# A change to a kernel

A Trainium2 kernel in Tile for eight cores. Each change is traced through the code before it is run; then its result is given, and at the end why.

## The inputs

From the reference program:

~~~python
D_MODEL = 1024
BATCH = 1
SEQ = 256
DEPTH = 2
N_HEADS = 8
N_KV_HEADS = 2
HEAD_DIM = 64
GQA_GROUP = N_HEADS // N_KV_HEADS
WINDOW = 128
ATTN_BLOCK = WINDOW
Q_DIM = N_HEADS * HEAD_DIM
KV_DIM = N_KV_HEADS * HEAD_DIM
N_BUCKETS = 32
MAX_DISTANCE = 128
POOL_WINDOWS = (2, 4, 8, 16)
POOL_GROUPS = 4
POOL_GROUP_DIM = 128
POOL_DIM = POOL_GROUPS * POOL_GROUP_DIM
GMLP_CHUNK = 128
GMLP_GROUPS = 4
GMLP_DIM = 512
GMLP_GROUP_DIM = GMLP_DIM // GMLP_GROUPS
N_BRANCHES = 3
GATE_DIM = N_BRANCHES * D_MODEL
SPLIT_POINTS = (Q_DIM, Q_DIM + KV_DIM, Q_DIM + 2 * KV_DIM, Q_DIM + 2 * KV_DIM + POOL_DIM, Q_DIM + 2 * KV_DIM + POOL_DIM + GMLP_DIM, Q_DIM + 2 * KV_DIM + POOL_DIM + 2 * GMLP_DIM)
IN_DIM = Q_DIM + 2 * KV_DIM + POOL_DIM + 2 * GMLP_DIM + GATE_DIM
PEER_HEADS = 8
N_KEYS = 128
N_EXPERTS = N_KEYS * N_KEYS
PEER_TOPK = 16
PEER_QDIM = 256
PEER_HALF = PEER_QDIM // 2
PEER_BLOCK = 128
EPS = 1e-6
NEG_INF = -1e30
kernel_name = "hybrid_gated_swa_pool_gmlp_peer"
def setup_float32(seed: int = 0) -> dict:
    key = jax.random.key(0)
    ks = jax.random.split(key, 24)
    f32 = jnp.float32
    L, D = DEPTH, D_MODEL
    def nrm(k, shape, scale):
        return jax.random.normal(k, shape, f32) * scale
    return {
        "x": nrm(ks[0], (BATCH, SEQ, D), 1.0),
        "rel_bias": nrm(ks[1], (N_BUCKETS, N_HEADS), 0.5),
        "final_gain": 1.0 + nrm(ks[2], (D,), 0.02),
        "attn_norm_gain": 1.0 + nrm(ks[3], (L, D), 0.02),
        "w_in": nrm(ks[4], (L, D, IN_DIM), D ** -0.5),
        "b_gate": nrm(ks[5], (L, GATE_DIM), 0.02),
        "attn_sinks": nrm(ks[6], (L, N_HEADS), 0.5),
        "w_pool": nrm(ks[7], (L, POOL_GROUPS, POOL_GROUP_DIM, POOL_GROUP_DIM), POOL_GROUP_DIM ** -0.5),
        "pool_scale": 1.0 + nrm(ks[8], (L, POOL_DIM), 0.02),
        "gmlp_v_gain": 1.0 + nrm(ks[9], (L, GMLP_DIM), 0.02),
        "w_spatial": nrm(ks[10], (L, GMLP_GROUPS, GMLP_CHUNK, GMLP_CHUNK), GMLP_CHUNK ** -0.5),
        "b_spatial": 1.0 + nrm(ks[11], (L, GMLP_GROUPS, GMLP_CHUNK), 0.02),
        "w_branch_a": nrm(ks[12], (L, Q_DIM, D), Q_DIM ** -0.5),
        "w_branch_b": nrm(ks[13], (L, POOL_DIM, D), POOL_DIM ** -0.5),
        "w_branch_c": nrm(ks[14], (L, GMLP_DIM, D), GMLP_DIM ** -0.5),
        "w_out": nrm(ks[15], (L, D, D), D ** -0.5),
        "ffn_norm_gain": 1.0 + nrm(ks[16], (L, D), 0.02),
        "peer_w_query": nrm(ks[17], (L, D, PEER_HEADS * PEER_QDIM), D ** -0.5),
        "peer_sub_keys1": nrm(ks[18], (L, N_KEYS, PEER_HALF), PEER_HALF ** -0.5),
        "peer_sub_keys2": nrm(ks[19], (L, N_KEYS, PEER_HALF), PEER_HALF ** -0.5),
        "peer_expert_u": nrm(ks[20], (L, N_EXPERTS, D), D ** -0.5),
        "peer_expert_v": nrm(ks[21], (L, N_EXPERTS, D), PEER_HEADS ** -0.5),
    }
def setup_float32(seed=0):
    import zlib
    import numpy as np
    out = dict(_drawn_inputs(seed))
    spreads = {}
    factors = {'final_gain': 2.777,
     'b_gate': 2.976,
     'attn_sinks': 4.851,
     'gmlp_v_gain': 3.179,
     'b_spatial': 2.674}
    for name, (base, spread) in spreads.items():
        noise = np.random.default_rng([zlib.crc32(name.encode()), seed]).standard_normal(out[name].shape)
        drawn = base * np.exp(spread * noise) if base else spread * noise
        out[name] = __import__('jax').numpy.asarray(drawn.astype(out[name].dtype))
    for name, factor in factors.items():
        out[name] = (out[name] * factor).astype(out[name].dtype)
    return out
def setup_inputs():
    return {k: jnp.asarray(v).astype(jnp.bfloat16) for k, v in setup_float32(0).items()}
~~~

## The kernel

This version passes the check below. Parts that the changes do not touch are left out, as marked.

~~~python
import math
import numpy as np
import ml_dtypes
import concourse.bass as bass
from concourse import mybir
BF = mybir.dt.bfloat16
F32 = mybir.dt.float32
U32 = mybir.dt.uint32
ALU = mybir.AluOpType
ACT = mybir.ActivationFunctionType
X = mybir.AxisListType.X
G8 = [list(range(8))]
AB = ("core_a", "core_b")
# ... lines 14 to 20 stand in the diff
        "attn_norm_gain": (None, ABH),
        "ffn_norm_gain": (None, ABH),
        "final_gain": (ABH,),
# ... lines 24 to 66 left out
def kernel(tc, ins, outs):
    nc = tc.nc
    V, S, P, T = nc.vector, nc.scalar, nc.gpsimd, nc.tensor
    out = outs[0]
    ET = mybir.EngineType
    pid = nc.sync.partition_id()
    sg, skv = nc.sync.snap(pid // 2), nc.sync.snap(pid // 4)
    vpid = V.partition_id()
    vn, vkv = V.snap(vpid % 2), V.snap(vpid // 4)
    band_d = nc.inline_tensor(_band_table(), name="band_tab")
# ... lines 77 to 80 left out
    with contextlib.ExitStack() as st:
        cp = st.enter_context(tc.sbuf_pool(name="const", bufs=1))
        wp = st.enter_context(tc.sbuf_pool(name="weights", bufs=1))
        up = st.enter_context(tc.sbuf_pool(name="unat", bufs=10))
        vp = st.enter_context(tc.sbuf_pool(name="vexp", bufs=16))
        kp = st.enter_context(tc.sbuf_pool(name="work", bufs=1))
        rp = st.enter_context(tc.sbuf_pool(name="route", bufs=2))
        pp = st.enter_context(tc.psum_pool(name="psum", bufs=1))
        st.enter_context(tc.manual_schedule(engines={ET.PE, ET.Activation, ET.DVE, ET.SP}))
        def mm(name, shape, dt=F32):
            return pp.tile(shape, dt, name=name, tag="mm", bufs=4)
        def tp(name, shape, dt=BF):
            return pp.tile(shape, dt, name=name, tag="tp", bufs=2)
        def acc(name, shape, dt=F32):
            return pp.tile(shape, dt, name=name, tag="acc", bufs=2)
        def coll(*moves):
            with tc.collective(replica_groups=G8, shared_outs=[m[0] for m in moves], sems=len(moves)) as cc:
                incs = [cc.remote_dma_broadcast_einops(d, s, remote_sem=cc.sems[i], **{kind: pat})
                        for i, (d, s, kind, pat) in enumerate(moves)]
                for i in reversed(range(len(moves))):
                    cc.wait_inc(cc.sems[i], incs[i], acquire=[moves[i][0]])
        hist = []
        depth = [100]
        def ld(dst, src, after=None):
            d = nc.sync.dma_start(out=dst, in_=src)
            dep = mybir.DependencyInfo(mybir.DependencyClass.Sync, mybir.DependencyReason.DATA)
            if len(hist) >= depth[0]:
                tc.add_manual_dep(d.ins, hist[-depth[0]], dep, reason="load window")
            if after is not None:
                tc.add_manual_dep(d.ins, after.ins.name, dep, reason="load gate")
            hist.append(d.ins.name)
            return d
        xnat = cp.tile([128, 2, 128], BF, name="xnat")
        ld(xnat[:], ins["x"][0, :, :].rearrange("(a p) d -> p a d", p=128))
        ident = cp.tile([128, 128], BF, name="ident")
        nc.scalar.dma_start(out=ident[:], in_=ident_d[:, :])
        spid = nc.scalar.partition_id()
        gb = cp.tile([128, 5], BF, name="gb")
        nc.scalar.dma_start(out=gb[:, 0:2], in_=ins["attn_norm_gain"][:, :].rearrange("l p -> p l"))
        rb = cp.tile([33, 2], BF, name="rb")
        V.memset(rb[:], NEG)
        dum = cp.tile([128, 1], F32, name="dum")
        V.memset(dum[:], 1.0)
        nc.scalar.dma_start(out=rb[0:32, :], in_=ins["rel_bias"][:, :])
# ... lines 125 to 132 stand in the diff
        V.memset(mh_c[:], -0.5)
        qz = cp.tile([128, 2, 128], BF, name="qz")
        V.memset(qz[:], 0.0)
# ... lines 136 to 138 left out
        e_c = cp.tile([128, 16], F32, name="e_c")
        V.memset(e_c[:], math.e)
        iotaJ = cp.tile([128, 128, 16], BF, name="iotaJ")
        iota16 = cp.tile([128, 16], F32, name="iota16")
        W = [{}, {}]
        def load_attn0(l):
            w = W[l]
            wi = ins["w_in"][l, :, :].rearrange("(k p) c -> p k c", p=128)
            w["kv"] = wp.tile([128, 8, 256], BF, name="w_kv")
            ld(w["kv"][:], wi[:, :, 512:768])
            w["q"] = wp.tile([128, 8, 128], BF, name="w_q")
            ld(w["q"][:], wi[:, :, bass.ds(sg * 128, 128)])
        def load_attn(l, after=None):
            w = W[l]
            wi = ins["w_in"][l, :, :].rearrange("(k p) c -> p k c", p=128)
# ... lines 154 to 163 stand in the diff
            w["wpool"] = wp.tile([128, 128], BF, name="wpool")
            sm(w["wpool"][:], ins["w_pool"][l, 0, :, :])
            w["bs"] = wp.tile([128, 128], BF, name="bs")
            sm(w["bs"][:], ins["b_spatial"][l, 0, :].partition_broadcast(128))
            w["sink"] = wp.tile([128, 2], BF, name="sink")
            sm(w["sink"][:], ins["attn_sinks"][l, :].partition_broadcast(128))
            w["vec"] = wp.tile([128, 5], BF, name="vec")
# ... lines 171 to 181 stand in the diff
                ld(t[:], ins[nm][l, :, :].rearrange("(g p) d -> p g d", p=128))
                w["wb"][b] = t
            w["wo"] = wp.tile([128, 8, 128], BF, name="wo")
            ld(w["wo"][:], ins["w_out"][l, :, :].rearrange("(k p) d -> p k d", p=128))
        def load_q(l):
            w = W[l]
            w["kn"] = wp.tile([128, 2, 128], BF, name="kn")
            ld(w["kn"][:, 0, :], ins["peer_sub_keys1"][l, :, :])
# ... lines 190 to 197 stand in the diff
            W[l]["un"][i] = t
        def load_v(l, i, after=None):
            t = vp.tile([128, 1024], BF, name="vt")
            ld(t[:], ins["peer_expert_v"][l, i * 128:(i + 1) * 128, :], after)
            W[l]["v"][i] = t
        def utr(l, i, eng):
            w = W[l]
            if "ut" not in w:
                w["ut"] = wp.tile([128, 16, 8, 128], BF, name="ut")
            ps = tp("ps_ut", [128, 8, 128])
            for k in range(8):
                T.transpose(ps[:, k, :], w["un"][i][:, k * 128:(k + 1) * 128], ident[:])
            dst = w["ut"][:, i, :, :]
            def evac():
                if eng == "v":
# ... lines 213 to 231 stand in the diff
            V.tensor_copy(kk[:], w["kv"][:, :, bass.ds(vkv * 64, 64)].unsqueeze(2).to_broadcast([128, 8, 2, 64]))
            w["kk"] = kk
        def prep_vz(l):
            w = W[l]
            V.tensor_copy(w["vz"][:, :, 0:64], w["kv"][:, :, bass.ds(vkv * 64 + 128, 64)])
        def prep_small(l):
            w = W[l]
            vf = wp.tile([128, 5], F32, name="vecf")
            V.tensor_scalar(vf[:, 0:2], w["vec"][:, 0:2], 0.5, None, op0=ALU.mult)
            V.tensor_copy(vf[:, 1:2], w["vec"][:, 1:2])
            V.tensor_scalar(vf[:, 2:5], w["vec"][:, 2:5], 0.5, None, op0=ALU.mult)
            w["vecf"] = vf
            sf = wp.tile([128, 2, 2], F32, name="sinkf")
            V.tensor_copy(sf[:, 0, :], w["sink"][:])
            V.tensor_scalar(sf[:, 1, :], w["sink"][:], -1.0, None, op0=ALU.mult)
            w["sinkf"] = sf
            bsf = wp.tile([128, 128], BF, name="bsf")
            V.tensor_scalar(bsf[:], w["bs"][:], 0.5, None, op0=ALU.mult)
            w["bsf"] = bsf
        def prep_spatial(l):
            w = W[l]
            ps = tp("ps_ws", [128, 128])
            T.transpose(ps[:], w["wsn"][:], ident[:])
            wst = wp.tile([128, 128], BF, name="wst")
            S.copy(wst[:], ps[:])
            P.affine_select(out=wst[:], in_=wst[:], compare_op=ALU.is_ge, fill=0.0, base=0,
                            pattern=[[1, 128]], channel_multiplier=-1)
            w["wst"] = wst
        def prep_query(l):
            w = W[l]
            ps = tp("ps_kt", [128, 2, 128])
            for h in range(2):
                T.transpose(ps[:, h, :], w["kn"][:, h, :], ident[:])
            kt = wp.tile([128, 2, 128], BF, name="kt")
            S.copy(kt[:], ps[:])
            w["kt"] = kt
            w["M"] = wp.tile([128, 8, 256], BF, name="M")
        def prep_query_half(l, h):
            w = W[l]
            ps = tp("ps_wqt", [128, 8, 128])
            for k in range(8):
                T.transpose(ps[:, k, :], w["wq"][:, k, h * 128:(h + 1) * 128], ident[:])
            wqt = wp.tile([128, 8, 128], BF, name="wqt", tag="un_wqt")
            if l == 0:
                V.tensor_copy(wqt[:], ps[:])
            else:
                S.copy(wqt[:], ps[:])
            return lambda: prep_query_m(l, h, wqt)
        def prep_query_m(l, h, wqt):
            w = W[l]
            for q4 in range(2):
                p_ = acc("ps_M", [128, 4, 128])
                for k4 in range(4):
                    T.matmul(p_[:, k4, :], wqt[:, q4 * 4 + k4, :], w["kt"][:, h, :], start=True, stop=True)
                dst = w["M"][:, q4 * 4:q4 * 4 + 4, h * 128:(h + 1) * 128]
                if q4 == 0:
                    S.copy(dst, p_[:])
                else:
                    V.tensor_copy(dst, p_[:])
        load_attn0(0)
        xs = cp.tile([128, 256], F32, name="xs")
        ps = tp("ps_x", [128, 256])
        for a in range(2):
            T.transpose(ps[:, a * 128:(a + 1) * 128], xnat[:, a, :], ident[:])
        V.tensor_copy(xs[:], ps[:])
        gall = cp.tile([128, 5], F32, name="gall")
        V.tensor_copy(gall[:, 0:2], gb[:, 0:2])
        def send_begin():
# ... lines 300 to 348 stand in the diff
        P.iota(iota16[:], pattern=[[1, 16]], base=0, channel_multiplier=0, allow_small_or_imprecise_dtypes=True)
        rbx = cp.tile([33, 2, 128], BF, name="rbx")
        V.tensor_copy(rbx[:], rb[:].unsqueeze(2).to_broadcast([33, 2, 128]))
        hexp = kp.tile([128, 2, 512], BF, name="hexp", tag="p2")
# ... lines 353 to 359 stand in the diff
            nc.sync.dma_start(out=scratch[:, :], in_=hexp[:].rearrange("p h m -> p (h m)"))
        def bias_load():
# ... lines 362 to 417 stand in the diff
            ps_s = mm("ps_s", [128, 2, 256])
            if l == 1:
                vz(0)
            for h in range(2):
                T.matmul(ps_s[:, h, :], qz[:, h, :], kT[:], start=True, stop=True)
# ... lines 423 to 469 stand in the diff
            V.reciprocal(rdn[:], dn2[:])
            prn = kp.tile([128, 2, 256], BF, name="prn")
            for h in range(2):
                V.tensor_scalar(prn[:, h, :], pr[:, h, :], rdn[:, h:h + 1], None, op0=ALU.mult)
# ... lines 474 to 479 stand in the diff
                    T.matmul(p_[:], w["g"][:, k, b * 128:(b + 1) * 128], xg[:, k, :], start=(k == 0), stop=(k == 7))
            def gate2(b, p_):
                gs = kp.tile([128, 256], F32, name="gs", bufs=2)
                V.tensor_tensor(gs[:], p_[:], rsb, op=ALU.mult)
# ... lines 484 to 496 stand in the diff
                p_ = tp("ps_pt", [128, 2, 128])
# ... lines 498 to 541 stand in the diff
            gate(0, g0, range(8))
# ... lines 543 to 554 stand in the diff
                ub[b] = t_
            branch(0)
            branch(1)
            branch(2)
            V.tensor_tensor(ub[0], ub[0], ub[1], op=ALU.add)
            mb = kp.tile([128, 256], BF, name="mb")
            V.tensor_tensor(mb[:], ub[0], ub[2], op=ALU.add)
# ... lines 562 to 579 stand in the diff
            for a in range(2):
                p_ = mm("ps_fs", [128, 2, 128])
                for k in range(8):
                    m_ = T.matmul(p_[:].rearrange("p h c -> p (h c)"), xg[:, k, a * 128:(a + 1) * 128], w["M"][:, k, :], start=(k == 0), stop=(k == 7))
                    first_s = first_s or m_
                s_ = rp.tile([128, 2, 128], F32, name="sc")
                S.copy(s_[:], p_[:])
                sc.append(s_)
                if a == 0:
                    dg = stat_dg(rst)
                    ps_b = mm("ps_b", [128, 256])
                    T.matmul(ps_b[:], ones_f[:], dg[:], start=True, stop=True)
# ... lines 592 to 598 stand in the diff
                v16[a] = rp.tile([128, 2, 16], F32, name="v16")
                i16[a] = rp.tile([128, 2, 16], U32, name="i16")
                s2[a] = rp.tile([128, 2, 128], F32, name="s2")
# ... lines 602 to 605 left out
            def top_b(a):
# ... lines 607 to 611 left out
                V.tensor_tensor(cand[:, 0:128].rearrange("p (a b) -> p a b", a=8),
                                v16[a][:, 0, 0:8].unsqueeze(2).to_broadcast([128, 8, 16]),
                                v16[a][:, 1, :].unsqueeze(1).to_broadcast([128, 8, 16]), op=ALU.add)
                V.tensor_scalar(cand[:, 128:136], v16[a][:, 0, 8:16], v16[a][:, 1, 0:1], None, op0=ALU.add)
# ... lines 616 to 618 left out
            def top_c(a):
# ... lines 620 to 628 left out
                V.tensor_scalar(df[:], c16[:], c16[:, 0:1], rst[:, a:a + 1], op0=ALU.subtract, op1=ALU.mult)
                ex = rp.tile([128, 16], F32, name="ex")
                P.tensor_tensor(ex[:], e_c[:], df[:], op=ALU.pow)
# ... lines 632 to 636 left out
                V.scalar_tensor_tensor(ab[:, 0, :], p16[:], -120.0, ai[:, 0, :], op0=ALU.add, op1=ALU.max)
# ... lines 638 to 642 left out
                sm = rp.tile([128, 1], F32, name="sm")
# ... lines 644 to 651 left out
            def share(a):
                ps_r = tp("ps_r", [16, 3, 128])
                for j in range(3):
                    T.transpose(ps_r[:, j, :], R[a][:, j, :], ident[:])
                Rt = rp.tile([16, 3, 128], BF, name="Rt")
                S.copy(Rt[:], ps_r[:])
                Ra[a] = rp.tile([128, 3, 128], BF, name="Ra")
                coll((Ra[a][:], Rt[:], "repeat", "R p a t -> S (R p) a t"))
            def onehot(a, part=None):
                if part == 1:
                    return onehot2(a)
                Ro = oh[a] = rp.tile([128, 3, 16], BF, name="Ro")
                V.tensor_copy(Ro[:], Ra[a][:, :, bass.ds(vpid * 16, 16)])
                ohI = oh[a, 0] = kp.tile([128, 128, 16], BF, name="ohI", tag="p3")
                V.tensor_tensor(ohI[:], Ro[:, 0, :].unsqueeze(1).to_broadcast([128, 128, 16]), iotaJ[:], op=ALU.is_equal)
                if part is None:
                    onehot2(a)
# ... lines 669 to 674 left out
            def gmat(a):
                ohJ, gI = oh[a]
                Gs = kp.tile([128, 128, 16], BF, name="Gs")
                for q4 in range(4):
                    p_ = mm("ps_G", [128, 4, 128])
                    for t4 in range(4):
                        t_ = q4 * 4 + t4
                        T.matmul(p_[:, t4, :], ohJ[:, :, t_], gI[:, :, t_], start=True, stop=True)
                    dst = Gs[:, :, q4 * 4:q4 * 4 + 4].rearrange("p i t -> p t i")
                    if a == 1 and q4 % 2:
                        V.tensor_copy(dst, p_[:])
                    else:
                        S.copy(dst, p_[:])
                Gr[a] = kp.tile([128, 8, 256], BF, name="Gr", tag="gB" if a else "gA")
                coll((Gr[a][:], Gs[:].rearrange("p (S i) t -> p S (i t)", S=8), "rearrange", "R p S f -> S p R f"))
            ge = kp.tile([128, 16, 256], BF, name="ge")
            def coefs(a, i0, i1):
                g_ = ge[:, i0:i1, a * 128:(a + 1) * 128].rearrange("p i (r t) -> p r i t", r=8)
                V.tensor_tensor(g_, g_, Gr[a][:].rearrange("p r (i t) -> p r i t", i=16)[:, :, i0:i1, :], op=ALU.mult)
            def outmm(a, q, d4s):
                o_, n_ = ((0, 4), (4, 2), (6, 2))[q]
                if d4s[0] == 0:
                    ps2[a, q] = acc("ps_out", [128, n_, 128])
                p_ = ps2[a, q]
                for d4 in d4s:
                    d = o_ + d4
                    for i in range(16):
                        T.matmul(p_[:, d4, :], w["v"][i][:, d * 128:(d + 1) * 128], ge[:, i, a * 128:(a + 1) * 128], start=(i == 0), stop=(i == 15))
            def outev(a, q):
# ... lines 704 to 706 left out
                S.copy(ps2[a][:, o_:o_ + n_, :], ps2[a, q][:])
                if q == 2:
                    Prs[a] = kp.tile([128, 8, 128], BF, name="Pr", tag="p3" if a else "p1")
                    coll((Prs[a][:], ps2[a][:], "rearrange", "R p S t -> S p R t"))
            def psum_x(a):
# ... lines 712 to 721 stand in the diff
                        T.matmul(p_[:, i2, :], w["ut"][:, 2 * j + i2, k, :], hT[:, k, :], start=(k == 0), stop=(k == 7))
                S.activation(ge[:, 2 * j:2 * j + 2, :], p_[:], ACT.Gelu_apprx_tanh)
            top_a(0)
            hT = kp.tile([128, 8, 256], BF, name="hT", tag="p1")
            for k4 in range(2):
                V.tensor_tensor(hT[:, k4 * 4:k4 * 4 + 4, :], xg[:, k4 * 4:k4 * 4 + 4, :], rsh[:].unsqueeze(1).to_broadcast([128, 4, 256]), op=ALU.mult)
            top_b(0)
            act(0)
            act(1)
            top_c(0)
            act(2)
# ... lines 733 to 739 stand in the diff
            act(3)
            act(4)
            onehot(0)
# ... lines 743 to 765 stand in the diff
            outev(0, 0)
            outmm(0, 1, (0, 1))
            outmm(0, 2, (0, 1))
            coefs(1, 0, 16)
            qm = None
            if l == 0:
                prep_query(1)
                qm = prep_query_half(1, 0)
            outev(0, 1)
            outev(0, 2)
            if l == 0:
                prep_attn(1)
                prep_vz(1)
                prep_small(1)
# ... lines 780 to 792 stand in the diff
            outev(1, 2)
# ... lines 794 to 805 stand in the diff
~~~

## The check

Each version is built for the chip and then run in the instruction-level simulator with its race detector on. The run must end, and the outputs must be finite and agree with the reference within bounds. A version can fail by a data race, a semaphore race, a deadlock, NaN or inf, wrong values, a read of memory that it has not written, or a refusal by the build. The simulator fills memory that was never written with NaN and refuses most reads of bytes that still belong to an earlier tile. Tile gives a tile its slot at its first write; tiles of one tag take their slots in the order in which the code first writes them, while other ready work may be reordered; a deadlock over slots is found when the kernel is built.

## Change 1, to the kernel above

~~~diff
--- before.py
+++ after.py
@@ -14,7 +14,7 @@
 ABH = ("core_a", "core_b", "hbm")
 EPS = 1e-6
 NEG = -1e30
-NU = 10
+NU = 9
 def input_shard_spec():
     return {
         "x": (None, None, ABH),
@@ -125,8 +125,9 @@
         buck = cp.tile([33, 512], BF, name="buck")
         nc.scalar.dma_start(out=buck[:], in_=buck_d[bass.ds(spid % 2, 1), :, :].rearrange("o b m -> b (o m)"))
         band = cp.tile([128, 2, 128], BF, name="band")
-        ones_b = cp.tile([128, 128], BF, name="ones_b")
-        V.memset(ones_b[:], 1.0)
+        xsg = cp.tile([128, 256], F32, name="xsg")
+        ones_b = cp.tile([128, 1], BF, name="ones_b")
+        V.memset(ones_b[:], 1.0 / 1024)
         ones_f = cp.tile([128, 128], F32, name="ones_f")
         V.memset(ones_f[:], 1.0)
         mh_c = cp.tile([128, 2], F32, name="mh_c")
@@ -154,10 +155,10 @@
             for nm, base in (("gv", 1792), ("gu", 1280)):
                 w[nm] = wp.tile([128, 8, 128], BF, name="w_" + nm)
                 ld(w[nm][:], wi[:, :, bass.ds(sg * 128 + base, 128)], after)
+                if l == 0 and nm == "gv":
+                    bias_store()
             w["vz"] = wp.tile([128, 8, 192], BF, name="w_vz")
             ld(w["vz"][:, :, 64:192], wi[:, :, bass.ds(sg * 128 + 768, 128)])
-            if l == 0:
-                bias_store()
             sm = (lambda o, i: nc.sync.dma_start(out=o, in_=i))
             w["wsn"] = wp.tile([128, 128], BF, name="wsn")
             sm(w["wsn"][:], ins["w_spatial"][l, 0, :, :])
@@ -171,11 +172,15 @@
             sm(w["vec"][:, 0:1], ins["gmlp_v_gain"][l, :].rearrange("(p o) -> p o", o=1))
             sm(w["vec"][:, 1:2], ins["pool_scale"][l, :].rearrange("(p o) -> p o", o=1))
             sm(w["vec"][:, 2:5], ins["b_gate"][l, :].rearrange("(b r) -> r b", b=3)[bass.ds(pid * 128, 128), :])
+            if l == 0:
+                sm(band[:], band_d[bass.ds(pid, 1), :, :, :].rearrange("o c s t -> s (o c) t"))
+                bias_load()
             w["g"] = wp.tile([128, 8, 384], BF, name="w_g")
             for b in (1, 2, 0):
                 ld(w["g"][:, :, b * 128:(b + 1) * 128], wi[:, :, bass.ds(pid * 128 + 2304 + 1024 * b, 128)])
-                if l == 0 and b == 1:
-                    bias_load()
+            if l == 0:
+                start_u(0)
+                topup(0, 4)
             w["wb"] = [None] * 3
             for b, nm in ((1, "w_branch_b"), (2, "w_branch_c"), (0, "w_branch_a")):
                 t = wp.tile([128, 4, 128], BF, name=nm)
@@ -190,8 +195,13 @@
             ld(w["kn"][:, 1, :], ins["peer_sub_keys2"][l, :, :])
             w["wq"] = wp.tile([128, 8, 256], BF, name="wq")
             ld(w["wq"][:], ins["peer_w_query"][l, :, :].rearrange("(k p) c -> p k c", p=128))
-            w["un"] = [None] * 16
-            w["v"] = [None] * 16
+        def start_u(l):
+            W[l]["un"] = [None] * 16
+            W[l]["v"] = [None] * 16
+        def topup(l, lim=16, after=None):
+            while uload[l] < min(lim, udone[l] + NU):
+                load_u(l, uload[l], after)
+                uload[l] += 1
         def load_u(l, i, after=None):
             t = up.tile([128, 1024], BF, name="un")
             ld(t[:], ins["peer_expert_u"][l, i * 128:(i + 1) * 128, :], after)
@@ -213,19 +223,17 @@
                     V.tensor_copy(dst, ps[:])
                 else:
                     S.copy(dst, ps[:])
-                if i + NU < 16:
-                    if l == 0:
-                        load_u(l, i + NU)
-                    else:
-                        held.append(i + NU)
             return evac
         udone = [0, 0]
-        held = []
+        uload = [0, 0]
+        hold = [False]
         def fill(l, n, engs="vs"):
             for _ in range(n):
                 if udone[l] < 16:
                     utr(l, udone[l], engs[_ % len(engs)])()
                     udone[l] += 1
+                    if not hold[0]:
+                        topup(l)
         def prep_attn(l):
             w = W[l]
             kk = wp.tile([128, 8, 2, 64], BF, name="w_kk")
@@ -300,49 +308,57 @@
             xg = kp.tile([128, 8, 256], BF, name="xg", bufs=2)
             sta = kp.tile([128, 2, 8, 1], F32, name="sta", bufs=2)
             return xg, sta
-        def send_x(gc, xg, sta, halves):
+        def send_x(gc, xg, sta, halves, ps=None, half=False):
             lo, hi = halves[0] * 128, halves[-1] * 128 + 128
             sl = slice(lo, hi)
             xb = kp.tile([128, 256], BF, name="xb", bufs=2)
-            xb_i = V.tensor_scalar(xb[:, sl], xs[:, sl], gall[:, gc:gc + 1], None, op0=ALU.mult)
+            if ps is None:
+                xb_i = V.tensor_scalar(xb[:, sl], xs[:, sl], gall[:, gc:gc + 1], None, op0=ALU.mult)
+            else:
+                xb_i = V.scalar_tensor_tensor(xb[:, sl], ps, (ghalf if half else gall)[:, gc:gc + 1], xsg[:, sl], op0=ALU.mult, op1=ALU.add)
+                if half:
+                    V.scalar_tensor_tensor(xs[:, sl], ps, 0.5, xs[:, sl], op0=ALU.mult, op1=ALU.add)
+                else:
+                    V.tensor_tensor(xs[:, sl], ps, xs[:, sl], op=ALU.add)
             sq = kp.tile([128, 256], BF, name="sq", bufs=2)
             S.activation(sq[:, sl], xs[:, sl], ACT.Square)
             ps_t = mm("ps_t", [128, 2])
             for a in halves:
-                T.matmul(ps_t[:, a:a + 1], sq[:, a * 128:(a + 1) * 128], ones_b[:, 0:1], start=True, stop=True)
+                T.matmul(ps_t[:, a:a + 1], sq[:, a * 128:(a + 1) * 128], ones_b[:], start=True, stop=True)
             stt = kp.tile([128, 2], F32, name="stt", bufs=2)
             V.tensor_copy(stt[:, halves[0]:halves[-1] + 1], ps_t[:, halves[0]:halves[-1] + 1])
             coll((xg[:, :, sl], xb[:, sl], "repeat", "R p t -> S p R t"),
                  *[(sta[:, a, :, :], stt[:, a:a + 1], "repeat", "R p o -> S p R o") for a in halves])
             return xb_i
-        def stat_rst(sta, halves=(0, 1), rst=None):
-            if rst is None:
-                rst = kp.tile([128, 2], F32, name="rst", bufs=2)
+        def next_gain(gc):
+            V.tensor_scalar(xsg[:], xs[:], gall[:, gc:gc + 1], None, op0=ALU.mult)
+        def stat_rst(sta, halves=(0, 1)):
+            rst = kp.tile([128, 2], F32, name="rst", bufs=2)
             hs = slice(halves[0], halves[-1] + 1)
             ss = kp.tile([128, 2], F32, name="ss", bufs=2)
             V.tensor_reduce(ss[:, hs], sta[:, hs, :, 0], axis=X, op=ALU.add)
-            mst = kp.tile([128, 2], F32, name="mst", bufs=2)
-            V.tensor_scalar(mst[:, hs], ss[:, hs], 1.0 / 1024, EPS, op0=ALU.mult, op1=ALU.add)
-            P.tensor_tensor(rst[:, hs], mst[:, hs], mh_c[:, hs], op=ALU.pow)
+            P.tensor_scalar(rst[:, hs], ss[:, hs], EPS, -0.5, op0=ALU.add, op1=ALU.pow)
             return rst
         def stat_dg(rst):
             dg = kp.tile([128, 256], F32, name="dg")
-            for a in range(2):
-                V.tensor_scalar(dg[:, a * 128:(a + 1) * 128], identf[:], rst[:, a:a + 1], None, op0=ALU.mult)
+            V.tensor_scalar(dg[:, 0:128], identf[:], rst[:, 0:1], None, op0=ALU.mult)
+            S.mul(dg[:, 128:256], identf[:], rst[:, 1:2])
             return dg
         def final(a):
             rst = stat_rst(sta, (a,))
             ob = kp.tile([128, 1024], BF, name="ob", tag="gB" if a else "gA")
             for h in range(2):
-                ps = tp("ps_f", [128, 4, 128])
-                for k in range(4):
-                    T.transpose(ps[:, k, :], xg[:, h * 4 + k, a * 128:(a + 1) * 128], ident[:])
+                k0, k1 = (0, 3) if h == 0 else (3, 8)
+                cs = slice(k0 * 128, k1 * 128)
+                ps = tp("ps_f", [128, k1 - k0, 128])
+                for k in range(k0, k1):
+                    T.transpose(ps[:, k - k0, :], xg[:, k, a * 128:(a + 1) * 128], ident[:])
                 src_ = ps[:].rearrange("p k d -> p (k d)")
                 if h:
-                    V.tensor_scalar(ob[:, 512:1024], src_, rst[:, a:a + 1], None, op0=ALU.mult)
+                    V.tensor_scalar(ob[:, cs], src_, rst[:, a:a + 1], None, op0=ALU.mult)
                 else:
-                    S.mul(ob[:, 0:512], src_, rst[:, a:a + 1])
-                nc.sync.dma_start(out=out[0, a * 128:(a + 1) * 128, h * 512:(h + 1) * 512], in_=ob[:, h * 512:(h + 1) * 512])
+                    S.mul(ob[:, cs], src_, rst[:, a:a + 1])
+                nc.sync.dma_start(out=out[0, a * 128:(a + 1) * 128, cs], in_=ob[:, cs])
         xg, sta = send_begin()
         xb_i = send_x(0, xg, sta, (0, 1))
         P.iota(iotaJ[:], pattern=[[1, 128], [0, 16]], base=0, channel_multiplier=0, allow_small_or_imprecise_dtypes=True)
@@ -353,7 +369,7 @@
         for h in range(2):
             ps = mm("ps_h", [128, 512])
             T.matmul(ps[:], rbx[:, h, :], buck[:], start=True, stop=True)
-            V.tensor_copy(hexp[:, h, :], ps[:])
+            (V.tensor_copy if h else S.copy)(hexp[:, h, :], ps[:])
         bias = cp.tile([128, 2, 256], BF, name="bias")
         sap = scratch[:, :]
         def bias_store():
@@ -362,56 +378,61 @@
             nc.sync.dma_start(out=bias[:], in_=bass.AP(sap.tensor, 127, [[1023, 128], [512, 2], [1, 256]]))
         depth[0] = 3
         load_attn(0, xb_i)
-        nc.sync.dma_start(out=band[:], in_=band_d[bass.ds(pid, 1), :, :, :].rearrange("o c s t -> s (o c) t"))
         depth[0] = 2
         load_q(0)
-        for i in range(NU):
-            load_u(0, i)
+        topup(0)
         V.tensor_copy(gall[:, 2:5], gb[:, 2:5])
+        ghalf = cp.tile([128, 5], F32, name="ghalf")
+        V.tensor_scalar(ghalf[:], gall[:], 0.5, None, op0=ALU.mult)
         identf = cp.tile([128, 128], F32, name="identf")
         V.tensor_copy(identf[:], ident[:])
         prep_attn(0)
+        next_gain(2)
         for l in range(2):
             w = W[l]
             rst = stat_rst(sta)
             xn = kp.tile([128, 8, 128], BF, name="xn", tag="Gs")
             V.tensor_copy(xn[:], xg[:, :, bass.ds(vn * 128, 128)])
-            pA = mm("psA", [128, 2, 256])
+            rtn = kp.tile([128, 1], F32, name="rtn")
+            V.tensor_copy(rtn[:], rst[:, bass.ds(vn, 1)])
+            pK = mm("psK", [128, 256])
             for k in range(8):
-                kmm = T.matmul(pA[:, 0, :], w["kk"][:, k, :, :].rearrange("p a d -> p (a d)"), xg[:, k, :], start=(k == 0), stop=(k == 7))
+                kmm = T.matmul(pK[:], w["kk"][:, k, :, :].rearrange("p a d -> p (a d)"), xg[:, k, :], start=(k == 0), stop=(k == 7))
                 if k == 0:
                     k_first = kmm
             if l == 1:
-                depth[0] = 4
-                for i in held:
-                    load_u(1, i, k_first)
-                for i in range(8):
-                    load_v(1, i, k_first)
+                depth[0] = 3
+                topup(1, 16, k_first)
             dg = stat_dg(rst)
-            pB = mm("psB", [128, 3, 128])
+            pQ = mm("psQ", [128, 128])
             for k in range(8):
-                T.matmul(pB[:, 0, :], w["q"][:, k, :], xn[:, k, :], start=(k == 0), stop=(k == 7))
-            T.matmul(pA[:, 1, :], ones_f[:], dg[:], start=True, stop=True)
+                T.matmul(pQ[:], w["q"][:, k, :], xn[:, k, :], start=(k == 0), stop=(k == 7))
+            pG = mm("psG", [128, 2, 128])
             for k in range(8):
-                T.matmul(pB[:, 1, :], xn[:, k, :], w["gv"][:, k, :], start=(k == 0), stop=(k == 7))
+                T.matmul(pG[:, 0, :], xn[:, k, :], w["gv"][:, k, :], start=(k == 0), stop=(k == 7))
+            pR = acc("psR", [128, 256])
+            T.matmul(pR[:], ones_f[:], dg[:], start=True, stop=True)
             for k in range(8):
-                T.matmul(pB[:, 2, :], w["gu"][:, k, :], xn[:, k, :], start=(k == 0), stop=(k == 7))
+                T.matmul(pG[:, 1, :], w["gu"][:, k, :], xn[:, k, :], start=(k == 0), stop=(k == 7))
             gB = kp.tile([128, 4, 256], F32, name="gB", tag="gB")
             gA = kp.tile([128, 4, 256], F32, name="gA", tag="gA")
             rsb = gB[:, 3, :]
-            S.copy(rsb, pA[:, 1, :])
+            xx, x2, vu = (gB[:, i, :].rearrange("p (a t) -> p a t", a=2) for i in range(3))
+            S.mul(xx[:, 0, :], pG[:, 0, :], rtn[:])
+            S.copy(rsb, pR[:])
+            S.activation(x2[:, 0, :], xx[:, 0, :], ACT.Square)
+            kT = kp.tile([128, 256], BF, name="kT")
+            V.tensor_tensor(kT[:], pK[:], rsb, op=ALU.mult)
             rsn = kp.tile([128, 128], F32, name="rsn")
-            kT = kp.tile([128, 256], BF, name="kT")
-            V.tensor_tensor(kT[:], pA[:, 0, :], rsb, op=ALU.mult)
             V.tensor_copy(rsn[:], gB[:, 3, bass.ds(vn * 128, 128)])
-            rtn = kp.tile([128, 1], F32, name="rtn")
-            V.tensor_copy(rtn[:], rst[:, bass.ds(vn, 1)])
             for h in range(2):
                 r = slice(64 * h, 64 * h + 64)
-                V.scalar_tensor_tensor(qz[r, h, :], pB[r, 0, :], 0.125, rsn[r, :], op0=ALU.mult, op1=ALU.mult)
+                V.scalar_tensor_tensor(qz[r, h, :], pQ[r, :], 0.125, rsn[r, :], op0=ALU.mult, op1=ALU.mult)
+            V.tensor_scalar(x2[:, 0, :], x2[:, 0, :], 0.044715, 1.0, op0=ALU.mult, op1=ALU.add)
+            V.tensor_tensor(x2[:, 0, :], x2[:, 0, :], xx[:, 0, :], op=ALU.mult)
             if l == 0:
                 prep_vz(0)
-            pC = mm("psC", [128, 2, 192])
+            pC = acc("psC", [128, 2, 192])
             def vz(a):
                 for k in range(8):
                     T.matmul(pC[:, a, :], xg[:, k, a * 128:(a + 1) * 128], w["vz"][:, k, :], start=(k == 0), stop=(k == 7))
@@ -423,47 +444,45 @@
             if l == 0:
                 vz(0)
             vz(1)
-            later = None
-            if l == 1:
-                later = utr(1, udone[1], "v")
-                udone[1] += 1
-            xx, x2, vu = (gB[:, i, :].rearrange("p (a t) -> p a t", a=2) for i in range(3))
-            S.mul(xx[:, 0, :], pB[:, 1, :], rtn[:])
-            V.tensor_tensor(xx[:, 1, :], pB[:, 2, :], rsn[:], op=ALU.mult)
-            S.activation(x2, xx, ACT.Square)
+            if l == 0:
+                prep_small(0)
+                prep_spatial(0)
+            S.activation(x2[:, 0, :], x2[:, 0, :], ACT.Tanh, scale=math.sqrt(2 / math.pi))
+            zt = kp.tile([128, 2, 128], BF, name="zt")
+            for a in range(2):
+                S.mul(zt[:, a, :], pC[:, a, 64:192], rst[:, a:a + 1])
             lg = kp.tile([128, 2, 256], F32, name="lg", tag="lg")
             nmx = kp.tile([128, 2], F32, name="nmx")
-            if l == 0:
-                prep_small(0)
             nm = kp.tile([128, 2], F32, name="nm")
+            pr = kp.tile([128, 2, 256], BF, name="pr")
+            den = kp.tile([128, 2], F32, name="den")
+            vsq = kp.tile([128, 128], F32, name="vsq")
+            gst = kp.tile([128, 1], F32, name="gst")
             for h in range(2):
                 V.tensor_tensor(lg[:, h, :], ps_s[:, h, :], bias[:, h, :], op=ALU.add)
                 if h == 0:
-                    V.tensor_scalar(x2, x2, 0.044715, 1.0, op0=ALU.mult, op1=ALU.add)
+                    V.scalar_tensor_tensor(vu[:, 0, :], x2[:, 0, :], 1.0, xx[:, 0, :], op0=ALU.add, op1=ALU.mult)
                 else:
-                    V.tensor_tensor(x2, x2, xx, op=ALU.mult)
+                    V.tensor_tensor(xx[:, 1, :], pG[:, 1, :], rsn[:], op=ALU.mult)
                 V.tensor_reduce(nmx[:, h:h + 1], lg[:, h, :], axis=X, op=ALU.max, negate=True)
                 V.tensor_tensor(nm[:, h:h + 1], nmx[:, h:h + 1], w["sinkf"][:, 1, h:h + 1], op=ALU.min)
-            zt = kp.tile([128, 2, 128], BF, name="zt")
-            for a in range(2):
-                S.mul(zt[:, a, :], pC[:, a, 64:192], rst[:, a:a + 1])
-            pr = kp.tile([128, 2, 256], BF, name="pr")
-            den = kp.tile([128, 2], F32, name="den")
-            S.activation(x2, x2, ACT.Tanh, scale=math.sqrt(2 / math.pi))
-            for h in range(2):
                 S.activation(pr[:, h, :], lg[:, h, :], ACT.Exp, bias=nm[:, h:h + 1], accum_out=den[:, h:h + 1])
+                if h == 0:
+                    S.activation(vsq[:], vu[:, 0, :], ACT.Square, accum_out=gst[:])
+            gsa = kp.tile([128, 8, 1], F32, name="gsa")
+            coll((gsa[:], gst[:], "repeat", "R p o -> S p R o"))
             es = kp.tile([128, 2], F32, name="es")
             V.tensor_tensor(es[:], nm[:], w["sinkf"][:, 0, :], op=ALU.add)
-            V.scalar_tensor_tensor(vu, x2, 1.0, xx, op0=ALU.add, op1=ALU.mult)
-            if later:
-                later()
             ese = kp.tile([128, 2], F32, name="ese")
             S.activation(ese[:], es[:], ACT.Exp)
-            vsq = kp.tile([128, 128], F32, name="vsq")
-            gst = kp.tile([128, 1], F32, name="gst")
-            S.activation(vsq[:], vu[:, 0, :], ACT.Square, accum_out=gst[:])
-            gsa = kp.tile([128, 8, 1], F32, name="gsa")
-            coll((gsa[:], gst[:], "repeat", "R p o -> S p R o"))
+            S.activation(x2[:, 1, :], xx[:, 1, :], ACT.Square)
+            ps_d = acc("ps_d", [128, 128])
+            for a in range(2):
+                T.matmul(ps_d[:], zt[:, a, :], band[:, a, :], start=(a == 0), stop=(a == 1))
+            later = []
+            for eng in "vs":
+                later.append(utr(l, udone[l], eng))
+                udone[l] += 1
             dn2 = kp.tile([128, 2], F32, name="dn2")
             V.tensor_tensor(dn2[:], den[:], ese[:], op=ALU.add)
             rdn = kp.tile([128, 2], F32, name="rdn")
@@ -474,6 +493,9 @@
             vd = kp.tile([128, 2, 2, 64], BF, name="vd")
             for a in range(2):
                 S.mul(vd[:, a, :, :], pC[:, a, 0:64].unsqueeze(1).to_broadcast([128, 2, 64]), rst[:, a:a + 1])
+            dT = kp.tile([128, 128], BF, name="dT")
+            S.copy(dT[:], ps_d[:])
+            later[0]()
             th = [None] * 3
             def gate(b, p_, ks):
                 for k in ks:
@@ -484,13 +506,8 @@
                 t_ = gA[:, b, :]
                 S.activation(t_, gs[:], ACT.Tanh, scale=0.5, bias=w["vecf"][:, 2 + b:3 + b])
                 th[b] = t_
-            ps_d = acc("ps_d", [128, 128])
-            for a in range(2):
-                T.matmul(ps_d[:], zt[:, a, :], band[:, a, :], start=(a == 0), stop=(a == 1))
             g1 = mm("ps_g", [128, 256])
             gate(1, g1, range(8))
-            g2 = mm("ps_g", [128, 256])
-            gate(2, g2, range(8))
             pT = kp.tile([128, 2, 2, 128], BF, name="pT")
             ps_pt = []
             for h in range(2):
@@ -498,44 +515,49 @@
                 for kc in range(2):
                     T.transpose(p_[:, kc, :], prn[:, h, kc * 128:(kc + 1) * 128], ident[:])
                 ps_pt.append(p_)
+            ps_yp = acc("ps_yp", [128, 128])
+            T.matmul(ps_yp[:], w["wpool"][:], dT[:], start=True, stop=True)
             V.tensor_copy(pT[:, 0], ps_pt[0][:])
             S.copy(pT[:, 1], ps_pt[1][:])
-            ps_o = []
-            for h in range(2):
-                p_ = mm("ps_o", [128, 128])
-                for kc in range(2):
-                    T.matmul(p_[:], vd[:, kc, :, :].rearrange("p a d -> p (a d)"), pT[:, h, kc, :], start=(kc == 0), stop=(kc == 1))
-                ps_o.append(p_)
+            pgm = kp.tile([128, 2, 128], BF, name="pgm")
+            S.mul(pgm[:, 0, :], ps_yp[:], w["vecf"][:, 1:2])
             gms = kp.tile([128, 1], F32, name="gms")
             V.tensor_reduce(gms[:], gsa[:].rearrange("p (g n) o -> p (n o) g", n=2)[:, bass.ds(vn, 1), :], axis=X, op=ALU.add)
             gmv = kp.tile([128, 1], F32, name="gmv")
             V.tensor_scalar(gmv[:], gms[:], 0.25 / 512, EPS, op0=ALU.mult, op1=ALU.add)
             rv = kp.tile([128, 1], F32, name="rv")
             P.tensor_tensor(rv[:], gmv[:], mh_c[:, 0:1], op=ALU.pow)
+            V.tensor_scalar(x2[:, 1, :], x2[:, 1, :], 0.044715, 1.0, op0=ALU.mult, op1=ALU.add)
+            V.tensor_tensor(x2[:, 1, :], x2[:, 1, :], xx[:, 1, :], op=ALU.mult)
+            S.activation(x2[:, 1, :], x2[:, 1, :], ACT.Tanh, scale=math.sqrt(2 / math.pi))
+            ps_o = []
+            for h in range(2):
+                p_ = acc("ps_o", [128, 128])
+                for kc in range(2):
+                    T.matmul(p_[:], vd[:, kc, :, :].rearrange("p a d -> p (a d)"), pT[:, h, kc, :], start=(kc == 0), stop=(kc == 1))
+                ps_o.append(p_)
             oT = kp.tile([128, 128], BF, name="oT")
             V.tensor_copy(oT[0:64, :], ps_o[0][0:64, :])
             S.copy(oT[64:128, :], ps_o[1][64:128, :])
-            og = kp.tile([128, 8, 128], BF, name="og", tag="og")
-            dT = kp.tile([128, 128], BF, name="dT")
-            S.copy(dT[:], ps_d[:])
-            ps_yp = acc("ps_yp", [128, 128])
-            T.matmul(ps_yp[:], w["wpool"][:], dT[:], start=True, stop=True)
-            if l == 0:
-                prep_spatial(0)
-            pgm = kp.tile([128, 2, 128], BF, name="pgm")
-            S.mul(pgm[:, 0, :], ps_yp[:], w["vecf"][:, 1:2])
-            pgb = wp.tile([128, 8, 128], BF, name="pgb", tag="un_wqt")
             vnb = kp.tile([128, 128], BF, name="vnb")
             V.tensor_scalar(vnb[:], vu[:, 0, :], rv[:], 0.5, op0=ALU.mult, op1=ALU.mult)
+            V.scalar_tensor_tensor(vu[:, 1, :], x2[:, 1, :], 1.0, xx[:, 1, :], op0=ALU.add, op1=ALU.mult)
             ps_mx = mm("ps_mx", [128, 128])
             T.matmul(ps_mx[:], vnb[:], w["wst"][:], start=True, stop=True)
             gt = kp.tile([128, 128], F32, name="gt")
             V.scalar_tensor_tensor(gt[:], ps_mx[:], w["vecf"][:, 0:1], w["bsf"][:], op0=ALU.mult, op1=ALU.add)
             V.tensor_tensor(pgm[:, 1, :], gt[:], vu[:, 1, :], op=ALU.mult)
-            pgc = kp.tile([128, 8, 128], BF, name="pgc", tag="p1")
+            og = kp.tile([128, 8, 128], BF, name="og", tag="og")
+            pga = kp.tile([128, 8, 2, 128], BF, name="pga", tag="p1")
             coll((og[:], oT[:], "repeat", "R p t -> S p R t"),
-                 (pgb[:], pgm[:, 0, :], "repeat", "R p t -> S p R t"),
-                 (pgc[:], pgm[:, 1, :], "repeat", "R p t -> S p R t"))
+                 (pga[:], pgm[:], "repeat", "R p b t -> S p R b t"))
+            later[1]()
+            topup(l)
+            if l == 1:
+                for i in range(4):
+                    load_v(1, i)
+            g2 = mm("ps_g", [128, 256])
+            gate(2, g2, range(8))
             gate2(1, g1)
             gate2(2, g2)
             g0 = mm("ps_g", [128, 256])
@@ -543,12 +565,12 @@
             gate2(0, g0)
             if l == 0:
                 prep_query(0)
-                fill(0, 2, "vs")
+                qm = prep_query_half(0, 0)
             ub = {}
             def branch(b):
                 p_ = mm("ps_y", [128, 256])
                 for g in range(4):
-                    rhs = (og, pgb, pgc)[b][:, 2 * g:2 * g + 2, :]
+                    rhs = og[:, 2 * g:2 * g + 2, :] if b == 0 else pga[:, 2 * g:2 * g + 2, b - 1, :]
                     T.matmul(p_[:], w["wb"][b][:, g, :], rhs, start=(g == 0), stop=(g == 3))
                 t_ = gA[:, 3, :] if b == 0 else kp.tile([128, 256], F32, name=f"ub{b}")[:]
                 V.scalar_tensor_tensor(t_, th[b], 1.0, p_[:], op0=ALU.add, op1=ALU.mult)
@@ -562,18 +584,21 @@
             mg = kp.tile([128, 8, 256], BF, name="mg", tag="p2")
             coll((mg[:], mb[:], "repeat", "R p t -> S p R t"))
             if l == 0:
-                prep_query_half(0, 0)()
-                prep_query_half(0, 1)()
+                qm()
+                qm = prep_query_half(0, 1)
+                fill(0, 1, "s")
             else:
                 fill(1, 3)
             ps_x = mm("ps_x2", [128, 256])
             for k in range(8):
                 T.matmul(ps_x[:], w["wo"][:, k, :], mg[:, k, :], start=(k == 0), stop=(k == 7))
-            V.scalar_tensor_tensor(xs[:], ps_x[:], 0.5, xs[:], op0=ALU.mult, op1=ALU.add)
             xg, sta = send_begin()
-            send_x(2 + l, xg, sta, (0, 1))
+            send_x(2 + l, xg, sta, (0, 1), ps_x[:], True)
             S.activation(dum[:], ones_f[:, 0:1], ACT.Gelu_apprx_tanh)
+            if l == 0:
+                qm()
             fill(l, 2, "vs")
+            next_gain(1 if l == 0 else 4)
             rst = stat_rst(sta)
             sc = []
             first_s = None
@@ -592,7 +617,7 @@
                     rsh = kp.tile([128, 256], BF, name="rsh")
                     S.copy(rsh[:], ps_b[:])
             depth[0] = 3
-            for i in range(0 if l == 0 else 8, 8 if l == 0 else 16):
+            for i in range(0 if l == 0 else 4, 10 if l == 0 else 16):
                 load_v(l, i, first_s)
             v16, i16, s2, cds, R, Ra, oh, Gr, Prs, ps2 = ({} for _ in range(10))
             def top_a(a):
@@ -712,10 +737,9 @@
                 p_ = mm("ps_sum", [128, 128])
                 for r in range(8):
                     T.matmul(p_[:], ident[:], Prs[a][:, r, :], start=(r == 0), stop=(r == 7))
-                ts = slice(a * 128, (a + 1) * 128)
-                V.tensor_tensor(xs[:, ts], p_[:], xs[:, ts], op=ALU.add)
+                return p_[:]
             def act(j):
-                fill(l, max(0, min(max(2 * j + 4, 13 + j if l else 0), 16) - udone[l]), "s")
+                fill(l, max(0, min(max(2 * j + 4, 11 + j if l else 0), 16) - udone[l]), "s")
                 p_ = mm("ps_act", [128, 2, 256])
                 for i2 in range(2):
                     for k in range(8):
@@ -733,7 +757,7 @@
             share(0)
             if l == 0:
                 depth[0] = 2
-                for i in range(8, 16):
+                for i in range(10, 16):
                     load_v(0, i)
             top_a(1)
             top_b(1)
@@ -743,23 +767,24 @@
             top_c(1)
             act(5)
             gmat(0)
+            if l == 0:
+                share(1)
             act(6)
-            share(1)
+            if l == 1:
+                share(1)
             act(7)
             coefs(0, 0, 14)
-            onehot(1, 0)
             coefs(0, 14, 16)
-            onehot(1, 1)
+            onehot(1)
             depth[0] = 2
             if l == 0:
                 load_q(1)
-                for i in range(6):
-                    load_u(1, i)
+                start_u(1)
+                topup(1, 6)
+                hold[0] = True
                 depth[0] = 3
                 load_attn0(1)
                 load_attn(1)
-                for i in range(6, NU):
-                    load_u(1, i)
             outmm(0, 0, (0, 1, 2))
             gmat(1)
             outmm(0, 0, (3,))
@@ -780,13 +805,9 @@
                 S.activation(dum[:], ones_f[:, 0:1], ACT.Exp)
             outmm(1, 0, (0, 1, 2, 3))
             outev(1, 0)
-            if l == 0:
-                qm()
-                qm = prep_query_half(1, 1)
             xg, sta = send_begin()
             gc = 1 if l == 0 else 4
-            psum_x(0)
-            send_x(gc, xg, sta, (0,))
+            send_x(gc, xg, sta, (0,), psum_x(0))
             outmm(1, 1, (0, 1))
             outev(1, 1)
             outmm(1, 2, (0, 1))
@@ -794,12 +815,15 @@
             if l == 0:
                 prep_spatial(1)
                 qm()
-                fill(1, 4)
+                qm = prep_query_half(1, 1)
+                fill(1, 2, "v")
             else:
                 final(0)
-            psum_x(1)
-            send_x(gc, xg, sta, (1,))
-            if l == 0:
-                fill(1, 2)
+            send_x(gc, xg, sta, (1,), psum_x(1))
+            if l == 0:
+                qm()
+                fill(1, 1, "s")
+                hold[0] = False
+                next_gain(3)
             else:
                 final(1)
~~~

### Trace

1. Hunks in order.
- `NU` 10 to 9; pool `unat` keeps 10 slots.
- New `xsg` (1024 B); `ones_b` becomes `[128,1]` of 1/1024.
- `bias_store` moves after `gv`; `band`, `start_u(0)`, `topup(0,4)` enter `load_attn(0)`, where `bias_load` moves ahead of `w_g`.
- `load_q` loses the `un`/`v` lists; `topup`, `uload`, `hold` replace `held`.
- `send_x` takes a PSUM operand; `next_gain`, new `stat_rst`, `stat_dg`, `final` split 3/5; one `hexp` copy on ScalarE; `ghalf`.
- `psA`/`psB` become `psK`, `psQ`, `psG` (mm) and `psR` (acc); `psC` moves to acc.
- GMLP halves separated; `gsa` collective earlier; two `utr` with deferred evacuations.
- `ps_o` moves to acc; `pga` (tag p1) replaces `pgb`/`pgc`; `load_v(1,0..3)` and `gate(2)` later.
- `qm` is deferred; `next_gain`, `load_v` ranges, `psum_x`, `act` target, `share`, `onehot` and the tail change.

2. Names. `load_attn(0, xb_i)` runs after `uload`, `udone`, `start_u`, `topup` and `bias_store` are bound. `start_u(0)` runs before `topup(0)`; `start_u(1)` before `topup(1, 6)`. `ghalf` is written before the only calls with `half=True`.

3. Do the `unat` loads fit 10 slots and precede their transposes? Layer 0 loads 0..3, then 4..8. Two `utr` give `udone`=2 and `topup` loads 9, 10. `fill(0,1)` loads 11 and `fill(0,2)` loads 12, 13. `act(0)` asks for 4 with 5 done, so nothing. `act(1)` does number 5 and loads 14; `act(2)` targets 8 and loads 15. Never more than 9 live.

4. Layer 1: 0..5 load with `hold` set later; tail fills do 2+1, so `udone`=3. `topup(1,16,k_first)` loads 6..11, 9 live. Two `utr` reach 5 and load 12, 13; `fill(1,3)` reaches 8 and loads 14, 15. `fill(1,2)` gives 10, and `act(5)` targets 16. `act(j)` reads `ut` 2j and 2j+1, always below the target. `hold[0] = False` comes after the tail fills and before the fills of the `l == 1` trip. Every index is loaded once.

5. Expert v tiles: layer 0 loads 0..9 then 10..15; layer 1 loads 0..3 then 4..15. Sixteen slots, sixteen tiles, with the old ones last read in layer 0's `outmm`.

6. Residual algebra. `xb = ps*ghalf[2+l] + xsg`, where `xsg = xs*gall[gc]`. `next_gain(2)` precedes layer 0's first such send; after it `next_gain(1)` uses the updated `xs`. The PEER sends use gc=1 for both halves, each with its own slice of `xsg` and `xs`. `next_gain(3)` follows, matching `2 + l` = 3, then `next_gain(4)` matches the last. Each send issues `xb` before `xs` is altered. Operands: one PSUM input, one SBUF input, fp32 scalar from SBUF. `psum_x(0)` returns `[128,128]`, equal to the slice width.

7. Statistics. 1/1024 is exact in bf16, so the eight partials sum to the mean. `P.tensor_scalar(... EPS, -0.5, op0=add, op1=pow)` equals the former chain. All its operands are SBUF fp32, so the PSUM ban on GpSimd is respected; pow already runs there as `tensor_tensor`. The Trainium skill does not say whether the scalar form is refused, which leaves a small doubt.

8. acc tag, two slots. Order: `psR`, `psC`, `ps_d`, `ps_yp`, `ps_o`, `ps_o`. `ps_d` follows `S.copy(rsb, pR)`. `ps_yp` needs `psC` or `ps_d` freed: the `vd` muls and the `dT` copy both stand ahead of it and depend on nothing later. `ps_o` twice needs `ps_d` and `ps_yp`; `S.mul(pgm[:, 0, :], ps_yp)` stands ahead of the ScalarE Tanh. No cycle.

9. mm tag, four slots: `psK`, `psQ`, `psG`, `ps_s`, then `g1` after `kT` frees `psK`. `ps_mx` follows `qz`; `g2` follows the `lg` and `xx[:, 1, :]` reads. `g1`, `g2`, `g0` live together at most, and each `gate2` follows.

10. tp tag, two slots: is there a deadlock? Both `utr` results occupy the two slots. `later[0]()` evacuates the first on VectorE, and `ps_pt[0]` takes it. `ps_pt[1]` then has the second ut result alive, whose evacuation `later[1]()` stands on ScalarE after `S.copy(pT[:, 1], ps_pt[1])`. If only that release could serve, it would be a cycle.

11. The other release: `V.tensor_copy(pT[:, 0], ps_pt[0][:])` reads only `ps_pt[0]`. VectorE's work just before it is `dn2`, `rdn`, `prn` and `later[0]()`, none of which needs `ps_pt[1]`. A slot goes at first write to whatever tile of the tag is next, from those freed. So TensorE's second pair of transposes waits for this copy, takes the same slot, and ScalarE's copy then goes on to `later[1]()`. Queue order per engine remains satisfiable. It closes on that VectorE copy, at a cost in time only.

12. GMLP data. `pG` group 1's `start` clears bits, not data, per the Trainium skill's PSUM page, and group 0 is complete, so its values remain. `S.mul(xx[:, 0, :], pG[:, 0, :])` is traced after all writes of that tile, and the same-bank pair is serialised. The chain Square, 0.044715/+1, times `xx`, Tanh, (1+t)x is the old formula for each half. `x2[:, 1]` is squared after `xx[:, 1]` is written in trip h=1. `rtn` is written before its ScalarE use.

13. Cross-engine order there: ScalarE's second Tanh waits for VectorE's `x2[:, 1]`, behind `gms`, hence behind the `gsa` collective, whose source `gst` is earlier on ScalarE. VectorE's `vu[:, 1, :]` waits for the Tanh. `rv` on GpSimd needs only `gmv`. No loop.

14. Collective: `pga` `[128,8,2,128]` matches "S p R b t" from `pgm` `[128,2,128]`. It takes 4096 B in tag p1, which `hT` already sizes at 4096. Branch 1 reads index 0 (pool), branch 2 index 1 (GMLP). The rhs is `[128,2,128]` like `og`.

15. `un_wqt`: `qm()` reads each wqt before the next `prep_query_half` writes. `M` is complete before `ps_fs`, since `qm()` stands before it. Layer 1's `ps_M` pairs come after `outev(1, 2)`.

16. `final`: slices 0..384 and 384..1024 cover the row; `ps` is at most 1280 B. `onehot(1)` does parts 0 and 1 together, and `ohI` follows `onehot(0)`'s reads. `share(1)` follows `top_c(1)` in both layers, the same on every core.

17. Space grows by about 0.8 KiB (`xsg` less `ones_b` and `mst`); the total cannot be formed because tiles are left out. `prep_small(0)` and `prep_spatial(0)` still precede `sinkf` and `wst`. `band` and `bias` loads precede their readers through tile tracking; the definition of `scratch` is left out.

18. Weighed: no fault follows from the printed lines. The riskiest new access is `ps_pt[1]` taking its slot in tp, closed by `V.tensor_copy(pT[:, 0], ps_pt[0][:])`; behind it comes pow in `P.tensor_scalar`. The forecast is that it will pass; if it does not, a slot deadlock is the likeliest failure.

Verdict before the run: it passes the check (chance of passing: 77 in 100).

### Result

The version was refused by the build.

~~~text
AssertionError: tensor_scalar on nc.gpsimd: op0=add and op1=pow must each be one of bypass, add, subtract, mult, max, min, is_equal, is_gt, is_ge, is_le, is_lt, the Pool engine's TENSOR_SCALAR op set (neuron-cc: NCC_IXCG966 "Instruction engine check failed (Pool)"; a bit-vector op pair is a Vector-engine-only form there, NCC_IBIR766). not_equal and the bit-vector ops run on nc.vector.tensor_scalar; divide, pow, mod and abs_max on neither engine's tensor_scalar
~~~

## Trying a fix

The message refuses a `tensor_scalar` on GpSimd whose pair is op0=add, op1=pow. Add is in its listed set; pow is not, and the message says that neither engine's `tensor_scalar` takes it. The change set this off in `stat_rst` with `P.tensor_scalar(rst[:, hs], ss[:, hs], EPS, -0.5, op0=ALU.add, op1=ALU.pow)`, which is traced at the first call. Step 7 judged it equal to the former chain and left only a doubt about the scalar form. A repair can add `EPS` and raise to -0.5 in separate instructions. GpSimd takes pow as `tensor_tensor`, as `rv` and `ex` show, and `mh_c` still holds -0.5 in both columns. Moving the line to VectorE would not help. The 1/1024 stays in `ones_b`. No other printed `tensor_scalar` uses pow.

~~~diff
--- before.py
+++ after.py
@@ -338,5 +338,6 @@
             ss = kp.tile([128, 2], F32, name="ss", bufs=2)
             V.tensor_reduce(ss[:, hs], sta[:, hs, :, 0], axis=X, op=ALU.add)
-            P.tensor_scalar(rst[:, hs], ss[:, hs], EPS, -0.5, op0=ALU.add, op1=ALU.pow)
+            V.tensor_scalar(ss[:, hs], ss[:, hs], EPS, None, op0=ALU.add)
+            P.tensor_tensor(rst[:, hs], ss[:, hs], mh_c[:, hs], op=ALU.pow)
             return rst
         def stat_dg(rst):
~~~

Both instructions use forms that the passing kernel already had: a VectorE add and the pow of two SBUF tensors on GpSimd. The add works in place on `ss` over identical bytes, so no tile is added. With `ones_b` at 1/1024 the scale is applied once. The build stopped while tracing, so a slot deadlock in `tp` or `acc`, or a space total too large through `xsg`, may still have been hidden. A pass is the likelier end. Chance of passing: 77 in 100.

The patched version passed the check.

The run confirms that the separate add and pow are accepted, that the refusal hid no further fault that the check reports, and that slots and space suffice; the patched version was not run on a chip. The patch cures the fault for the check. It gives up the single GpSimd instruction and puts one VectorE add back, in place on `ss`; the 1/1024 in `ones_b` and the absence of `mst` stay. No other printed line needs the same mend.

## Why change 1 failed

The deciding rule comes from the build's message: whether an operator is legal depends on the instruction form and on the engine, and pow is in the `tensor_scalar` set of neither GpSimd nor VectorE. Before the change, `stat_rst` kept within it by leaving multiply and add to `V.tensor_scalar` and pow to `P.tensor_tensor` with the filled tile `mh_c`.

On a chip. The build refuses this version, so no program exists and nothing reaches a chip.

The trace in hindsight. Step 7 went wrong. It closed the call by memory and dtype: "All its operands are SBUF fp32", and "pow already runs there as `tensor_tensor`". Legality of one instruction form was carried over to another. It did record a small doubt about the scalar form, and step 18 named the call second, yet the forecast was a pass and the likeliest failure was given as a slot deadlock. The patched version shows no such deadlock.

The printed code held a hint. Every `ALU.pow` in the printed lines of the kernel before the change is a `P.tensor_tensor` with a constant tile as one operand: `e_c` filled with `math.e`, and `mh_c` filled with -0.5. Keeping whole tiles of a constant suggests that no scalar form was available, though it does not prove it.

Step 9's "`g1`, `g2`, `g0` live together at most" leaves out `ps_mx`, which is first written between `g1` and `g2`; four slots still suffice, and the patched version has that order unchanged.

To carry over. When a change moves an operator to another instruction form or another engine, as here pow from `tensor_tensor` to `tensor_scalar` on GpSimd, check the operator against the set of that instruction on that engine; its use in another form there does not prove it legal. A constant kept as a full tile is a sign worth questioning before it is folded into an immediate.
